# A change to a kernel

A Trainium2 kernel in raw Bass. Each change is traced through the code before it is run; then its result is given, and at the end why.

## The inputs

From the reference program:

~~~python
D_MODEL = 1024
BATCH = 1
SEQ = 128
DEPTH = 2
DEC_BATCH = 1
DEC_SEQ = 128
PAST_LEN = 128
GRID_W = 64
N_EVEN = (DEPTH + 1) // 2
N_ODD = DEPTH // 2
A_WIDTH = D_MODEL // 2
A_HEAD = 64
A_HEADS = A_WIDTH // A_HEAD
DECAY_LORA = 64
ICLR_LORA = 64
GATE_LORA = 128
GN_EPS = 64e-5
B_WIDTH = D_MODEL - A_WIDTH
CONV_W = 31
A_COLS = 3 * A_WIDTH + 2 * DECAY_LORA + 2 * ICLR_LORA + GATE_LORA
A_SPLITS = (A_WIDTH, 2 * A_WIDTH, 3 * A_WIDTH, 3 * A_WIDTH + 2 * DECAY_LORA,
            3 * A_WIDTH + 2 * DECAY_LORA + 2 * ICLR_LORA)
EVEN_IN = A_COLS + 2 * B_WIDTH
C_HEAD = 64
C_HEADS = D_MODEL // (2 * C_HEAD)
C_INNER = C_HEADS * 2 * C_HEAD
ROPE_BASE = 10000.0
RMS_EPS = 1e-5
N_GROUPS = 4
EXPERTS_PER_GROUP = 8
N_EXPERTS = N_GROUPS * EXPERTS_PER_GROUP
TOP_K_INNER = 2
EXPERT_FF = 256
LN_EPS = 1e-5
DEEPNORM_ALPHA = (2 * DEPTH) ** 0.25
DEEPNORM_BETA = (8 * DEPTH) ** -0.25
F32 = jnp.float32
kernel_name = 'hybrid_rwkv7_conformer_diffattn_hmoe_dit_step'
~~~

The reference program's inputs, by name, type and shape:

~~~text
x_prompt: float32 [1, 128, 1024]
x_sample: float32 [1, 128, 1024]
state_wkv: float32 [1, 1, 2, 8, 64, 64]
cache_k: float32 [1, 1, 128, 8, 128]
cache_v: float32 [1, 1, 128, 8, 128]
c: float32 [1, 1024]
c_ctx: float32 [1024]
mod_w: float32 [2, 1024, 6144]
mod_b: float32 [2, 6144]
ln1_g: float32 [2, 1024]
ln1_b: float32 [2, 1024]
ln2_g: float32 [2, 1024]
ln2_b: float32 [2, 1024]
ev_in_w: float32 [1, 1024, 2944]
ev_pw_b: float32 [1, 1024]
ev_ts_mu: float32 [1, 1920]
ev_w0: float32 [1, 2, 512]
ev_w_up: float32 [1, 2, 64, 512]
ev_a0: float32 [1, 2, 512]
ev_a_up: float32 [1, 2, 64, 512]
ev_g_up: float32 [1, 128, 512]
ev_k_k: float32 [1, 512]
ev_k_a: float32 [1, 512]
ev_r_k: float32 [1, 8, 64]
ev_gn_g: float32 [1, 512]
ev_gn_b: float32 [1, 512]
ev_dw_w: float32 [1, 31, 512]
ev_dw_b: float32 [1, 512]
ev_cln_g: float32 [1, 512]
ev_cln_b: float32 [1, 512]
ev_out_w: float32 [1, 1024, 1024]
od_in_w: float32 [1, 1024, 3072]
od_lq1: float32 [1, 64]
od_lk1: float32 [1, 64]
od_lq2: float32 [1, 64]
od_lk2: float32 [1, 64]
od_subln_g: float32 [1, 128]
od_out_w: float32 [1, 1024, 1024]
rg_w: float32 [2, 1024, 4]
rg_b: float32 [2, 4]
re_w: float32 [2, 1024, 32]
re_b: float32 [2, 32]
ffn_w_gate: float32 [2, 32, 1024, 256]
ffn_w_up: float32 [2, 32, 1024, 256]
ffn_w_down: float32 [2, 32, 256, 1024]
~~~

## The kernel

This version passes the check below. Parts that the changes do not touch are left out, as marked.

~~~python
from contextlib import ExitStack
import numpy as np
import concourse.bass as bass
from concourse import mybir
F32 = mybir.dt.float32
I32 = mybir.dt.int32
ALU = mybir.AluOpType
ACT = mybir.ActivationFunctionType
AX = mybir.AxisListType.X
P = 128
D = 1024
KT = D // P
T = 128
NS = 2
H = 8
HD = 64
AW = 512
AT = AW // P
# ... lines 19 to 23 left out
ALPHA = 4 ** 0.25
# ... lines 25 to 29 left out
MAXS = 12
MINS = 2 * NS * T // (CH * NC)
# ... lines 32 to 66 left out
    return c
def rope_tables():
    nf = HD // 4
    inv = ROPE_BASE ** (-np.arange(nf, dtype=np.float64) / nf)
    tok = np.arange(T)
    pos = np.stack([tok // GRID_W, tok % GRID_W], 1)
    ang = pos[:, :, None] * inv[None, None, :]
    return np.stack([np.cos(ang), np.sin(ang)], 1).reshape(T, 4 * nf).astype(np.float32)
class Banks:
    def __init__(self, ps, banks, filled, drained):
        self.ps, self.banks, self.filled, self.drained = ps, banks, filled, drained
        self.no, self.by, self.nth, self.order = {}, {}, {}, []
        self.count = {e: 0 for e in drained}
        self.seen = {}
    def add(self, key, by):
        assert key not in self.no, key
        self.no[key] = len(self.order)
        self.order.append(key)
        self.by[key] = by
        self.count[by] += 1
# ... lines 87 to 92 stand in the diff
            old = self.order[n]
            pe.wait_ge(self.drained[self.by[old]], self.nth[old])
    def wait_filled(self, eng, key):
        eng.wait_ge(self.filled, self.no[key] + 1)
    def drained_by(self, ins, key):
        by = self.by[key]
        self.seen[by] = self.seen.get(by, 0) + 1
        assert self.seen[by] == self.nth[key], key
        ins.then_inc(self.drained[by], 1)
    def wait_drained(self, eng, key):
        eng.wait_ge(self.drained[self.by[key]], self.nth[key])
def copy3(eng, BK, key, hT, s, k0):
    BK.wait_filled(eng, key)
    dst = hT[:, k0:k0 + 4, s * T:(s + 1) * T]
    src = BK.bank(key).rearrange("p (k n) -> p k n", k=4)
    if BK.by[key] == "act":
        BK.drained_by(eng.activation(dst, src, ACT.Copy), key)
    else:
        BK.drained_by(eng.tensor_copy(dst, src), key)
class Steps:
    def __init__(self, eng, sem):
        self.eng, self.sem, self.n = eng, sem, 0
    def inc(self, ins):
        self.n += 1
        ins.then_inc(self.sem, 1)
        return self.n
    def wait(self, n=None):
        self.eng.wait_ge(self.sem, self.n if n is None else n)
    def link(self, ins):
        self.inc(ins)
        self.wait()
# ... lines 124 to 127 left out
def build(nc, a, o):
    ctx = ExitStack()
    sems = {}
    def S(name):
        if name not in sems:
            sems[name] = ctx.enter_context(nc.semaphore(name))
        return sems[name]
    arena = ctx.enter_context(nc.sbuf_tensor("arena", [P, ARENA], F32))
    meta = ctx.enter_context(nc.sbuf_tensor("meta", [1, 1, M_ALL], I32))
    ps = ctx.enter_context(nc.psum_tensor("ps", [P, 8, 512], F32))
# ... lines 138 to 157 left out
    lnp = view(lnp_at, 2 * D, "p (g n) -> p g n", g=2)
# ... lines 159 to 167 left out
    def sv(at, n, pattern=None, **sizes):
        assert at + n <= SCR, (at + n, SCR)
        return view(scr + at, n, pattern, **sizes)
# ... lines 171 to 177 left out
    BK = Banks(ps, [0, 1, 2, 3, 4, 5], filled, {"act": S("drained_act"), "dve": S("drained_dve"),
                                              "exp": S("drained_exp"), "gate": S("drained_gate")})
    chunks = []
    def chunk(name, src, cols, last):
        chunks.append((name, src, cols, last))
    for c in range(4):
        chunk(("mod", 0, c), a["mod_w"][0, c], 512, ("mod", 0, c))
    for c in range(6):
        n = min(4, 23 - 4 * c) * P
        last = 4 * c + n // P - 1
        key = ("pa", last) if last < NPA else ("pb", (last - NPA - 1) // 2 if (last - NPA) % 2 else (last - NPA) // 2)
        src = a["ev_in_w"][:, c * 4096:c * 4096 + 8 * n]
        chunk(("evin", c), src, n, key)
# ... lines 191 to 199 left out
    for c in range(6):
        chunk(("odin", c), a["od_in_w"][c], 512, ("qkv", 1, c))
# ... lines 202 to 208 left out
    def slot(name):
        i = at_chunk[name]
        cols = chunks[i][2]
        v = sv(PRE + ASIDE[name], 4096) if name in ASIDE else ring[:, turn[i] % 3, :]
        return v[:, 0:8 * cols].rearrange("p (k n) -> p k n", k=KT)
# ... lines 214 to 219 left out
    def load_chunk(sp, i):
        name, src, cols, _ = chunks[i]
        if name in ASIDE:
            sp.dma_start(sv(PRE + ASIDE[name], 8 * cols), src).then_inc(S("loaded_" + "_".join(map(str, name))), 16)
# ... lines 224 to 227 left out
        sp.dma_start(ring[:, r % 3, 0:8 * cols], src).then_inc(ring_ld[r % 3], 16)
# ... lines 229 to 240 left out
    for s in range(NS):
        for h2 in range(2):
            BK.add(("xT", "m0", s, h2), "act" if h2 == 0 else "dve")
# ... lines 244 to 247 left out
    for key in PROJECTION:
# ... lines 249 to 298 left out
    for key in WKV:
# ... lines 300 to 337 left out
    def plan_moe(l):
        for s in range(NS):
            for h2 in range(2):
                BK.add(("xT", f"e{l}", s, h2), "act" if s == 0 or h2 == 0 else "dve")
# ... lines 342 to 348 left out
    for s in range(NS):
        for h2 in range(2):
            BK.add(("xT", "m1", s, h2), "act" if s == 0 or h2 == 0 else "dve")
        BK.add(("qkv", s, 0), "act")
    for c in range(1, 6):
        for s in range(NS):
            BK.add(("qkv", s, c), "act")
    for h2 in range(2):
# ... lines 357 to 380 left out
    for key in ATT:
# ... lines 382 to 412 left out
    OB = sv(12032, 1024, "p (s n) -> p s n", s=NS)
    VT = sv(13056, 1024, "p (s n) -> p s n", s=NS)
# ... lines 415 to 435 left out
    bns = small[:, 112:144]
    lns = small[:, 144:160]
    zl = sv(0, 2048, "p (s n) -> p s n", s=NS)
    QKV = sv(0, 6144, "p (s n) -> p s n", s=NS)
    QR = sv(6144, 2048, "p (q n) -> p q n", q=2)
# ... lines 441 to 444 left out
    CV = sv(15360, 1024)
    CK = sv(16384, 1024)
    PB = [sv(at, 1024, "p (z m n) -> p z m n", z=2, m=2) for at in (17408, 18432, 23936)]
    AB = sv(19456, 1024, "p (b m n) -> p b m n", b=2, m=2)
    ATb = sv(20480, 1024, "p (b n) -> p b n", b=2)
    OO = sv(21504, 2048, "p (s n) -> p s n", s=NS)
    t1k = sv(8192, 1024)
    subg = sv(23552, 128)
    lqk = sv(23680, 256, "p (g n) -> p g n", g=4)
    lam = small[:, 160:168]
    sm1 = small[:, 168:232].rearrange("p (n c) -> p n c", c=16)
    inv = small[:, 264:296].rearrange("p (n c) -> p n c", c=4)
    zl1 = sv(6144, 2048, "p (s n) -> p s n", s=NS)
    assert turn[FIRST_OF_1] % 3 == 2
    EW = sv(0, 4 * 6144, "p (b n) -> p b n", b=4)
    er = ring_at
    def ev(at, n, pattern=None, **sizes):
        assert at + n <= 8192
        return view(er + at, n, pattern, **sizes)
    hb = ev(0, 2048, "p (s n) -> p s n", s=NS)
    xg = ev(2048, 1024, "p (k n) -> p k n", k=KT)
    ysb = ev(3072, 1024)
    zm = ev(3072, 2048, "p (s n) -> p s n", s=NS)
    sel = ev(5120, 256, "p (s n) -> p s n", s=NS)
    gsel = ev(5376, 512, "p (c s n) -> p c s n", c=2, s=NS)
    hid = ev(5888, 512, "p (c n) -> p c n", c=2)
    tH, tG = ev(6400, 256), ev(6656, 256)
    rw = ev(6912, 288, "p (k n) -> p k n", k=KT)
    rb = ev(7200, 36)
    rt_ = ev(7240, 952)
    R_LG, R_A, R_OHG, R_EX, R_T4, R_EIN, R_O1, R_O2, R_OH, R_NB, R_CMP, R_SL, R_ZERO, R_S, R_P1 = (
        0, 72, 80, 88, 96, 160, 176, 192, 208, 272, 400, 448, 512, 640, 704)
    R_P2, R_T, R_KV = 768, 832, 896
    GU = [(0, 2048), (2048, 4096)]
    DN = (4096, 6144)
    gates_hbm = nc.dram_tensor("gate_rows", (4, NS, D), F32, kind="Internal").ap()
    block = ctx.enter_context(nc.Block())
    def norm_no(l, w, s):
        return (l * 2 + w) * 2 + s
    def bias_at(n):
        return mbias3 if n == 3 else mbias[:, n % 3, :]
    def bias_dma(eng, n):
        l, c = MOD_ORDER[n]
        eng.dma_start(bias_at(n)[0:2, :], a["mod_b"][l:l + 1, c * 512:(c + 1) * 512].partition_broadcast(2))\
            .then_inc(S(f"ld_mbias{n % 3}" if n >= 4 else "ld_mbias_first"), 16)
    @block.sync
    def _(sp):
# ... lines 492 to 513 left out
        for l in range(2):
            BK.wait_filled(sp, ("mix", l, 1, 1))
            sp.dma_start(rw, a["r_w"][l].rearrange("p (k n) -> p k n", k=KT)).then_inc(S("ld_rw"), 16)
            sp.wait_ge(S("x_new"), norm_no(l, 0, 1) + 1)
# ... lines 518 to 530 left out
                load("gu1", *GU[1], c, first[c])
            for c in range(NC):
                load("down", *DN, c, first[c])
            steps = sp.value_load(meta[0:1, 0, 0:1], min_val=MINS, max_val=MAXS)
            with sp.Fori(1, steps) as it:
                expert = [sp.value_load(meta[0:1, 0, bass.ds(it * NC + (c + M_EID), 1)], min_val=0, max_val=NE - 1)
                          for c in range(NC)]
                fresh = [sp.value_load(meta[0:1, 0, bass.ds(it * NC + (c + M_LOAD), 1)], min_val=0, max_val=1)
                         for c in range(NC)]
                for h in range(2):
                    sp.wait_ge(S(f"gu{h}_done{l}"), it + 1)
                    for c in range(NC):
                        load(f"gu{h}", *GU[h], c, expert[c], cond=fresh[c])
                sp.wait_ge(S(f"down{l}"), it * 2 + 2)
                for c in range(NC):
                    load("down", *DN, c, expert[c], cond=fresh[c])
            if l == 0:
                sp.wait_ge(S("x_new"), norm_no(0, 1, 1) + 1)
                sp.dma_start(CK, a["cache_k"]).then_inc(S("ld_cache"), 16)
                sp.dma_start(CV, a["cache_v"]).then_inc(S("ld_cache"), 16)
# ... lines 551 to 559 stand in the diff
            BK.wait_drained(pool, MODS[n - 3])
            bias_dma(pool, n)
        pool.memset(raw, 0.0).then_inc(S("zeroed"), 1)
        pool.memset(glu, 0.0).then_inc(S("zeroed"), 1)
        pool.dma_start(w0b, a["ev_w0"].partition_broadcast(P)).then_inc(S("ld_w0"), 16)
        pool.dma_start(rope, a["rope"]).then_inc(S("ld_rope"), 16)
        for n in range(4, 7):
            bias_load(n)
        own = Steps(pool, S("pool_steps"))
        flat = lambda v: v.rearrange("p t n -> p (t n)")
        pool.wait_ge(S("keys"), 2)
        own.link(nc.gpsimd.tensor_tensor(flat(prod), flat(KZ[:, 0]), flat(KZ[:, 1]), ALU.add))
        for t in range(AT):
            own.inc(nc.gpsimd.tensor_scalar(prod[:, t, :], prod[:, t, :], vec[:, V_RK + t:V_RK + t + 1], None, ALU.mult))
        own.wait()
        nc.gpsimd.tensor_tensor(flat(prod), flat(prod), flat(R_), ALU.mult).then_inc(S("prod"), 1)
        pool.wait_ge(S("ops"), 8)
        pool.wait_ge(S("prod"), 1)
        BK.wait_filled(pool, ("V", 1))
        pool.dma_start(cln, a["ev_cln"].partition_broadcast(P)).then_inc(S("ld_cln"), 16)
        pool.dma_start(gnp, a["ev_gn"].partition_broadcast(P)).then_inc(S("ld_gn"), 16)
        states = 0
        for n, (l, c) in enumerate(MOD_ORDER[7:], 7):
            bias_load(n)
            while states < 4 and BK.no[("st", states)] < BK.no[("mod", l, c)]:
# ... lines 585 to 590 left out
        def ln_load(l, w):
# ... lines 592 to 595 left out
            else:
                pool.wait_ge(S("x_new"), 2 * n)
            pool.dma_start(lnp, a["ln"][n].partition_broadcast(P)).then_inc(S("ld_ln"), 16)
# ... lines 599 to 614 left out
        for l in range(2):
# ... lines 616 to 620 left out
            if l == 0:
                pool.wait_ge(S("sums_read"), NS)
# ... lines 623 to 627 left out
                BK.wait_drained(pool, ("qkv", 0, 3))
                pool.dma_start(o["cache_k"], QKV[:, 0, D:2 * D]).then_inc(S("cache_out"), 16)
                BK.wait_drained(pool, ("qkv", 0, 5))
# ... lines 631 to 634 left out
    def _(pe):
        def mod(l, c):
# ... lines 637 to 640 left out
            for k in range(KT):
                q = 32 * (k % 4)
                mm = pe.matmul(bank[q:q + 32, :], cond[:, k, :], w[:, k, :], start=(k < 4), stop=(k >= 4),
                               skip_group_check=True)
# ... lines 645 to 663 left out
        def transposes(key, tiles):
            BK.wait_free(pe, key)
            bank = BK.bank(key)
            for n, t in enumerate(tiles):
                mm = pe.transpose(bank[:, n * P:(n + 1) * P], t, ident)
            mm.then_inc(filled, 1)
        def x_transposes(tag):
            for s in range(NS):
                for h2 in range(2):
                    transposes(("xT", tag, s, h2), [x[:, s, (4 * h2 + n) * P:(4 * h2 + n + 1) * P] for n in range(4)])
        def wait_hT(tag):
            for h2 in range(2):
                BK.wait_drained(pe, ("xT", tag, 1, h2))
# ... lines 677 to 688 left out
        def out_tiles_0(s, h2):
            pe.wait_ge(S("mixed_a" if h2 == 0 else "mixed_b"), 2 * s + 2 if h2 == 0 else s + 1)
            src = VT if h2 == 0 else OB
            transposes(("oT", 0, s, h2), [src[:, s, t * P:(t + 1) * P] for t in range(AT)])
        def first_piece(i):
            if i == 0:
                pe.wait_ge(S("y_read"), 2)
# ... lines 696 to 698 left out
            for k in (2 * i, 2 * i + 1):
                mm = pe.matmul(ps[:, 6, :], hT[:, k, 0:T], slot(("out", 0, 0))[:, k, :], start=(k == 0), stop=(k == KT - 1))
# ... lines 701 to 710 left out
        for key in PROJECTION:
# ... lines 712 to 841 left out
        def wkv_start(u, half):
            s, z, q = UNITS[u]
            for i in (half, half + 2):
                b, t, h = 64 * half, 2 * q + i // 2, 4 * q + i
                mm = pe.matmul(ps[:, 6 + s, h * HD:(h + 1) * HD], OPS[b:b + 64, z, t, s, 1, :], S0[b:b + 64, z, t, :],
                               start=False, stop=False, skip_group_check=True)
            return mm
        def wkv_known(u):
            s, z, q = UNITS[u]
            if (z, q) == (1, 1):
                pe.wait_ge(S("y_read"), 2 * s + 1)
            for i in range(4):
                h = 4 * q + i
                pe.matmul(ps[:, 6 + s, h * HD:(h + 1) * HD], MAT[:, q, i, 3, :], VT[:, s, h * HD:(h + 1) * HD],
                          start=(z == 0 and h == 0), stop=False, skip_group_check=True)
# ... lines 857 to 859 left out
        def wkv_out(u):
# ... lines 861 to 865 left out
            for i in range(4):
                h = 4 * q + i
                mm = pe.matmul(ps[:, 6 + s, h * HD:(h + 1) * HD], MAT[:, q, i, 1, :], LX[:, q, LEVELS % 2, i, P:P + HD],
                               start=False, stop=(z == 1), skip_group_check=True)
# ... lines 870 to 895 left out
        for key in WKV:
# ... lines 897 to 933 left out
        def moe(l):
            for s in range(NS):
                pe.wait_ge(S("x_new"), norm_no(l, 0, s) + 1)
                for h2 in range(2):
                    transposes(("xT", f"e{l}", s, h2), [x[:, s, (4 * h2 + n) * P:(4 * h2 + n + 1) * P] for n in range(4)])
                for h2 in range(2):
                    BK.wait_drained(pe, ("xT", f"e{l}", s, h2))
# ... lines 941 to 965 left out
            key = ("eid", l)
            BK.wait_free(pe, key)
            pe.wait_ge(S("ended"), l + 1)
            pe.matmul(BK.bank(key)[0:1, 0:40], ones[0:32, 0:1], rt_[0:32, R_CMP:R_CMP + 40], start=True, stop=True)\
                .then_inc(filled, 1)
            for h in range(2):
                pe.sem_inc(S(f"gu{h}_done{l}"), 1)
            pe.sem_inc(S(f"down{l}"), 2)
            BK.wait_drained(pe, ("eid", l))
            BK.wait_drained(pe, ("hb", l, 1, 1))
            pe.wait_ge(S("zero"), l + 1)
            for n in range(4):
                pe.matmul(ps[:, n, :], rt_[:, R_ZERO:R_ZERO + P], cst[:, 0:512], start=True, stop=False,
                          skip_group_check=True)
            def gather(n):
                pe.wait_ge(S(f"selected{l}"), n + 1)
                for k in range(KT):
                    for s in range(NS):
                        mm = pe.matmul(ps[:, 4 + k // 4, (k % 4) * P:(k % 4 + 1) * P], hb[:, s, k * P:(k + 1) * P],
# ... lines 985 to 997 stand in the diff
            pe.wait_ge(S(f"meta{l}"), 1)
            steps = pe.value_load(meta[0:1, 0, 0:1], min_val=1, max_val=MAXS)
            with pe.Fori(0, steps) as n:
                pe.wait_ge(S(f"xg_act{l}"), n + 1)
                pe.wait_ge(S(f"xg_dve{l}"), n + 1)
                for h in range(2):
                    pe.wait_ge(S(f"gu{h}_loaded{l}"), n * 64 + 64)
                    for k in range(4 * h, 4 * h + 4):
                        for c in range(NC):
                            mm = pe.matmul(ps[32 * c:32 * c + 32, 6, :], xg[:, k, 32 * c:32 * c + 32],
                                           EW[:, c, k * 512:(k + 1) * 512],
                                           start=(k == 0), stop=(k == KT - 1), skip_group_check=True)
                    mm.then_inc(S(f"gu{h}_done{l}"), 1)
                pe.wait_ge(S(f"y_read{l}"), n + 1)
                pe.wait_ge(S(f"y_read_dve{l}"), n + 1)
                gather(n + 1)
                pe.wait_ge(S(f"gates{l}"), n + 1)
                pe.wait_ge(S(f"tG{l}"), n + 1)
                for s in range(NS):
                    pe.transpose(ps[:, 7, (2 + s) * P:(3 + s) * P], gsel[:, 0, s, :], ident)
                pe.wait_ge(S(f"hid{l}"), n + 1)
                for f in range(2):
                    mm = pe.transpose(ps[:, 7, f * P:(f + 1) * P], hid[:, 1, f * P:(f + 1) * P], ident)
                mm.then_inc(S(f"turned{l}"), 1)
                scatter(n - 1).then_inc(S(f"scattered{l}"), 1)
                pe.wait_ge(S(f"tH{l}"), n + 1)
                pe.wait_ge(S(f"xg_act{l}"), n + 2)
                pe.wait_ge(S(f"xg_dve{l}"), n + 2)
                pe.wait_ge(S(f"down_loaded{l}"), n * 64 + 64)
                for half in range(2):
                    for f in range(2):
                        for c in range(NC):
                            w = EW[:, c, 4096 + f * D + half * 512:4096 + f * D + half * 512 + 512]
                            mm = pe.matmul(ps[32 * c:32 * c + 32, 4 + half, :],
                                           tH[:, f * P + 32 * c:f * P + 32 * c + 32], w,
# ... lines 1033 to 1056 stand in the diff
        pe.wait_ge(S("ld_cache"), 32)
        for h2 in range(2):
            transposes(("cT1", h2), [CK[:, (4 * h2 + n) * P:(4 * h2 + n + 1) * P] for n in range(4)])
        for s in range(NS):
            for q in range(2):
                if s == 0:
                    BK.wait_drained(pe, ("qkv", 0, 2 * q + 1))
                else:
                    pe.wait_ge(S("roped"), q + 1)
                src = QKV[:, 0, q * D:(q + 1) * D] if s == 0 else QR[:, q, :]
                for h2 in range(2):
                    transposes(("qkT", s, q, h2), [src[:, (4 * h2 + n) * P:(4 * h2 + n + 1) * P] for n in range(4)])
        def out_tiles(s, h2):
            pe.wait_ge(S("attended"), 2 * s + h2 + 1)
            transposes(("oT", 1, s, h2), [OO[:, s, (4 * h2 + n) * P:(4 * h2 + n + 1) * P] for n in range(4)])
        def scores(n):
            s, hp = PAIRS1[n]
            BK.wait_drained(pe, ("qkT", s, 1, hp // 2))
            for z in range(2):
                BK.wait_free(pe, ("sc", s, hp, z))
# ... lines 1077 to 1111 left out
        for key in ATT:
# ... lines 1113 to 1131 left out
    def _(act):
        A = nc.scalar.activation
        own = Steps(act, S("act_steps"))
# ... lines 1135 to 1137 left out
        def copy(key, out, n=512):
# ... lines 1139 to 1147 left out
        def rsqrt(out, src, ready, n, done):
            act.wait_ge(S(ready), n)
            own.link(A(out, src, ACT.Ln))
# ... lines 1151 to 1159 left out
        for s in range(NS):
            modulated(("xT", "m0", s, 0), s, 0, 0, 0)
# ... lines 1162 to 1201 left out
        def decays(z, t):
            bank = take(("cum", z, t))
            act.wait_ge(S("centres"), z * AT + t + 1)
            for s in range(NS):
                own.inc(A(FG[:, 0, z, t, s, :], bank[:, s * 130:s * 130 + 129], ACT.Exp, bias=cb[:, 0, z, t, s:s + 1]))
                ins = A(FG[:, 1, z, t, s, :], bank[:, s * 130:s * 130 + 129], ACT.Exp,
                        bias=cb[:, 1, z, t, s:s + 1], scale=-1.0)
                if s == 0:
                    own.inc(ins)
# ... lines 1211 to 1249 left out
        def wkv_rhs(u):
            for half in range(2):
                key = ("rhs", u, half)
                src = take(key)[:, 0:2 * HD].rearrange("p (i n) -> p i n", i=2)
                BK.drained_by(A(LX[:, UNITS[u][2], 0, half::2, P:P + HD], src, ACT.Copy), key)
# ... lines 1255 to 1262 left out
        for key in WKV:
# ... lines 1264 to 1288 left out
        def norm_rsqrt(l, w, s):
            n = norm_no(l, w, s)
            rsqrt(lns[:, 8 + s:9 + s], lns[:, 4 + s:5 + s], "ln_var", n + 1, "ln_rstd")
        copy3(act, BK, ("oT", 0, 1, 0), hT, 1, 0)
        def moe(l):
            norm_rsqrt(l, 0, 0)
            for h2 in range(2):
                modulated(("xT", f"e{l}", 0, h2), 0, 4 * h2, l, 3)
# ... lines 1297 to 1299 left out
            modulated(("xT", f"e{l}", 1, 0), 1, 0, l, 3)
# ... lines 1301 to 1307 left out
            steps = act.value_load(meta[0:1, 0, 0:1], min_val=1, max_val=MAXS)
            act.sem_inc(S(f"y_read{l}"), 1)
            def gathered(n):
                act.wait_ge(S(f"gathered{l}"), n * 2 + 1)
                A(xg[:, 0:4, :].rearrange("p k n -> p (k n)"), ps[:, 4, :], ACT.Copy).then_inc(S(f"xg_act{l}"), 1)
            gathered(0)
            with act.Fori(0, steps) as n:
                act.wait_ge(S(f"gu1_done{l}"), n + 2)
                A(hid[:, 0, :], ps[:, 6, 0:256], ACT.Exp, scale=-1.0).then_inc(S(f"gate_exp{l}"), 1)
                gathered(n + 1)
                act.wait_ge(S(f"turned{l}"), n + 1)
                A(tH, ps[:, 7, 0:256], ACT.Copy).then_inc(S(f"tH{l}"), 1)
                act.wait_ge(S(f"scattered{l}"), n + 1)
                A(tG, ps[:, 7, 256:512], ACT.Copy).then_inc(S(f"tG{l}"), 1)
                act.wait_ge(S(f"down{l}"), n * 2 + 3)
                A(ysb[:, 0:512], ps[:, 4, :], ACT.Copy).then_inc(S(f"y_read{l}"), 1)
            norm_rsqrt(l, 1, 0)
            if l == 0:
                for h2 in range(2):
                    modulated(("xT", "m1", 0, h2), 0, 4 * h2, 1, 0)
            norm_rsqrt(l, 1, 1)
        moe(0)
        copy(("qkv", 0, 0), QKV[:, 0, 0:512])
        modulated(("xT", "m1", 1, 0), 1, 0, 1, 0)
        copy(("qkv", 1, 0), QKV[:, 1, 0:512])
        for c in range(1, 6):
            for s in range(NS):
                copy(("qkv", s, c), QKV[:, s, c * 512:(c + 1) * 512])
# ... lines 1336 to 1339 left out
        for h2 in range(2):
            keys_out(("cT1", h2), KTs[:, 4 * h2:4 * h2 + 4, 0:P])
        for s in range(NS):
            for q in range(2):
                for h2 in range(2):
                    hs = slice(4 * h2, 4 * h2 + 4)
                    dst = QT[:, s, hs, :] if q == 0 else (KTp[:, hs, :] if s == 0 else KTs[:, hs, P:2 * P])
                    keys_out(("qkT", s, q, h2), dst)
        def exps(n):
            s, hp = PAIRS1[n]
            nk = T * (s + 1)
            for z in range(2):
# ... lines 1352 to 1355 left out
                for m in range(2):
# ... lines 1357 to 1359 left out
                    if m == 0:
                        own.inc(ins)
# ... lines 1362 to 1382 left out
    def _(dve):
        V = nc.vector
        TT, TS, STT = V.tensor_tensor, V.tensor_scalar, V.scalar_tensor_tensor
        own = Steps(dve, S("dve_steps"))
# ... lines 1387 to 1390 left out
        def sig(ins, name):
            ins.then_inc(S(name), 1)
# ... lines 1393 to 1403 left out
        def fold(l, c):
            part = c // 2
            if c % 2 and part not in (2, 5):
                key = ("modT", l, part)
                src = take(key)[:, 0:16]
                dst = modT[:, l, part].rearrange("p k s -> p (k s)")
                BK.drained_by(TS(dst, src, 1.0 if part in (1, 4) else 0.0, None, ALU.add), key)
        def modulated(key, s, k0, l, part):
            bank = take(key)
            BK.wait_drained(dve, ("modT", l, part + 1))
            for n in range(4):
                k = k0 + n
                ins = TS(hT[:, k, s * T:(s + 1) * T], bank[:, n * P:(n + 1) * P], modT[:, l, part + 1, k, s:s + 1],
                         modT[:, l, part, k, s:s + 1], ALU.mult, ALU.add)
            BK.drained_by(ins, key)
        def gated_half(l, w, s, z, half, src):
            if half == 0:
                dve.wait_ge(S(f"ld_gbc{s}"), 16 * (2 * l + w + 1))
            ins = TT(z[:, s, half * 512:(half + 1) * 512], gbc[:, s, half * 512:(half + 1) * 512], src, ALU.mult)
            if (l, w, s, half) == (0, 0, 0, 0):
                own.link(ins)
            elif w == 0:
# ... lines 1426 to 1450 stand in the diff
        dve.wait_ge(S("cond_exp"), 1)
        cw = condw[:, 0:16]
        own.link(TS(cw, cw, 1.0, None, ALU.add))
        own.link(V.reciprocal(condw[:, 16:32], cw))
        own.link(V.memset(cond, 0.0))
        pairs = lambda at: condw[:, at:at + 16].rearrange("p (k s) -> p k s", s=NS)
        sig(TT(cond[:, :, 0:NS], pairs(32), pairs(16), ALU.mult), "cond")
        for c in range(2):
            mod(0, c)
            fold(0, c)
        dve.wait_ge(S("ld_vec"), 16)
        own.inc(TS(nvec[:, 0:15], vec[:, V_MU:V_MU + 15], -1.0, 1.0, ALU.mult, ALU.add))
        own.inc(TS(nvec[:, 15:30], vec[:, V_MU:V_MU + 15], 0.5, None, ALU.mult))
        own.inc(TS(nvec[:, 30:38], vec[:, V_A0:V_A0 + 8], -1.0, None, ALU.mult))
        own.inc(TS(nvec[:, 38:46], vec[:, V_PW:V_PW + 8], -1.0, None, ALU.mult))
        sig(TS(nvec[:, 46:50], vec[:, V_KA:V_KA + 4], -1.0, 1.0, ALU.mult, ALU.add), "vecs")
        dve.wait_ge(S("vecs"), 1)
        for c in range(2, 4):
            mod(0, c)
            fold(0, c)
        for s in range(NS):
            modulated(("xT", "m0", s, 1), s, 4, 0, 0)
        def shifted(i):
# ... lines 1474 to 1477 left out
            sig(STT(PA[:, i, :], nbr[:, i % 2, :], nvec[:, m:m + 1], PA[:, i, :], ALU.mult, ALU.add), "shifted")
            if i == 6:
                dve.wait_ge(S("lora_exp"), 2)
                for q in (0, 2):
                    own.link(TS(PA[:, q, :], PA[:, q, :], 1.0, None, ALU.add))
                    if q == 0:
                        own.link(V.reciprocal(PA[:, 0, :], PA[:, 0, :]))
                        sig(TS(PA[:, 0, :], PA[:, 0, :], 2.0, -1.0, ALU.mult, ALU.add), "lora")
                    else:
                        sig(V.reciprocal(PA[:, 2, :], PA[:, 2, :]), "lora")
                dve.wait_ge(S("shifted"), 7)
                for t in range(AT):
                    ins = TS(KK[:, t, :], K_[:, t, :], vec[:, V_KK + t:V_KK + t + 1], None, ALU.mult)
                    if t < AT - 1:
                        own.inc(ins)
                sig(ins, "kk")
        def gate_one(t):
            dve.wait_ge(S("eg"), t + 1)
            sig(TS(eg[:, t, :], eg[:, t, :], EXP_MAX, 1.0, ALU.min, ALU.add), "eg_one")
        def gated(t):
# ... lines 1498 to 1500 left out
            ins = STT(glu[:, t, :, PADC:PADC + T], bank[:, 0:256].rearrange("p (s n) -> p s n", s=NS),
# ... lines 1502 to 1505 left out
        def decay(n):
            s, z = n // 2, n % 2
            dve.wait_ge(S("lw_exp"), n + 1)
            sig(TS(lw[:, s, z, :], lw[:, s, z, :], EXP_MAX, 1.0, ALU.min, ALU.add), "lw_one")
        def learning_rate(z):
            BK.wait_drained(dve, ("a", z, 1))
            az = Ab[:, z].rearrange("p t n -> p (t n)")
            sig(TS(az, az, EXP_MAX, 1.0, ALU.min, ALU.add), "a_one")
        def centres(z):
            for t in range(AT):
                bank = take(("cum", z, t))
                mid = bank[:, 0:260].rearrange("p (s n) -> p s n", s=NS)[:, :, 64:65].rearrange("p s n -> p (s n)")
                own.inc(TS(cb[:, 0, z, t, :], mid, -1.0, None, ALU.mult))
                sig(TS(cb[:, 1, z, t, :], mid, 1.0, None, ALU.mult), "centres")
        flat = lambda v: v.rearrange("p t n -> p (t n)")
        def keys(z):
            dve.wait_ge(S("a_sig"), z + 1)
            for t in range(AT):
                own.inc(TS(KZ[:, z, t, :], Ab[:, z, t, :], vec[:, V_KA + t:V_KA + t + 1], nvec[:, 46 + t:47 + t],
                           ALU.mult, ALU.add))
            own.wait()
            sig(TT(flat(KZ[:, z]), flat(KZ[:, z]), flat(K_), ALU.mult), "keys")
            dve.wait_ge(S("keys"), z + 1)
            own.link(STT(flat(Ab[:, z]), flat(KK), -1.0, flat(Ab[:, z]), ALU.mult, ALU.mult))
# ... lines 1530 to 1551 left out
        own.link(STT(flat(KK), flat(KK), float(2 ** 16), sq, ALU.mult, ALU.mult))
# ... lines 1553 to 1561 left out
        def operands(z):
            BK.wait_drained(dve, ("cum", z, 3))
            for s in range(NS):
                f, at0 = (1, 0) if (z == 0) == (s == 1) else (0, 128)
                own.inc(V.tensor_copy(fsc[:, z, :, s], FG[:, f, z, :, s, at0]))
            BK.wait_filled(dve, ("cum", 1, 3))
            up, dn = ((0, slice(1, 129)), (1, slice(1, 129))) if z == 0 else ((1, slice(0, 128)), (0, slice(0, 128)))
            pre = (0, slice(0, 128)) if z == 0 else (1, slice(1, 129))
            for c, (src, (f, r)) in enumerate([(KK, pre), (R_, up), (Ab[:, z], dn), (KZ[:, z], dn)]):
                out = OPS[:, z, :, :, c, :].rearrange("p t s n -> p (t s) n")
                sig(TT(out, src.rearrange("p t (s n) -> p (t s) n", s=NS),
# ... lines 1573 to 1580 left out
        def start_states():
            dve.wait_ge(S("ld_s0"), 16)
            for z in range(2):
                for t in range(AT):
                    ins = TS(S0[:, z, t, :], S0[:, z, t, :], fsc[:, z, t, 1:2], None, ALU.mult)
                    if (z, t) != (1, 3):
                        own.inc(ins)
            sig(ins, "s0")
# ... lines 1589 to 1592 left out
        def conv(n):
            for _ in range(n):
# ... lines 1595 to 1597 left out
                src, w = glu[:, t, :, j:j + T], vec[:, V_DW + j * AT + t:V_DW + j * AT + t + 1]
                out = CONV[:, t, :].rearrange("p (s n) -> p s n", s=NS)
                if j == 0:
                    ins = TS(out, src, w, vec[:, V_DB + t:V_DB + t + 1], ALU.mult, ALU.add)
                else:
                    dve.wait_ge(S("conv"), taps[0] - AT + 1)
                    ins = STT(out, src, w, out, ALU.mult, ALU.add)
                sig(ins, "conv")
# ... lines 1606 to 1617 left out
        def group_norm(s, q, part):
            at = slice(256 * q, 256 * q + 256)
# ... lines 1620 to 1622 left out
            y, t, bank = yb[:, at], tb[:, at], ps[:, 6 + s, at]
            if part == 0:
# ... lines 1625 to 1628 left out
                sig(TT(four(y), four(bank), by(0), ALU.subtract), "y_read")
            elif part == 1:
                dve.wait_ge(S("y_read"), 2 * s + q + 1)
                own.link(TT(t, y, y, ALU.mult))
                own.link(V.tensor_reduce(eight(24), four(t), AX, ALU.add))
                sig(TS(eight(8), eight(24), 1.0 / HD, GN_EPS, ALU.mult, ALU.add), "gn_var")
            else:
# ... lines 1636 to 1640 left out
                sig(TT(VT[:, s, at], y, scaled[s][:, 1, at], ALU.add), "mixed_a")
        def cln_stats(s):
            bank = take(("cT", s))
            own.link(V.bn_stats(bns[:, 12:18], bank))
            own.link(V.bn_aggr(st8[:, 36 + 2 * s:38 + 2 * s], bns[:, 12:18].rearrange("p (n c) -> p n c", c=6)))
            sig(TS(st8[:, 34 + s:35 + s], st8[:, 37 + 2 * s:38 + 2 * s], LN_EPS, None, ALU.add), "cln_var")
            BK.drained_by(V.tensor_copy(OB[:, s, :], bank), ("cT", s))
            if s == 1:
                own.wait()
                sig(V.memset(small[:, 240:242], 0.0), "conv_read")
        def cln_norm(s):
# ... lines 1652 to 1654 left out
            own.link(STT(y, y, st8[:, 36 + 2 * s:37 + 2 * s], cln[:, 0, :], ALU.subtract, ALU.mult))
            dve.wait_ge(S("cln_rstd"), s + 1)
            own.link(STT(y, y, st8[:, 32 + s:33 + s], cln[:, 1, :], ALU.mult, ALU.add))
            sig(TS(sigb[s], y, -80.0, None, ALU.max), "cln_y")
        def cln_silu(s):
# ... lines 1660 to 1662 left out
            sig(TT(OB[:, s, :], OB[:, s, :], sigb[s], ALU.mult), "mixed_b")
# ... lines 1664 to 1677 left out
        def wkv_level(u, j):
# ... lines 1679 to 1684 left out
            if j < LEVELS - 2:
                for a2 in range(2):
                    key = ("LX", u, j, a2)
                    src = take(key)[:, 0:384].rearrange("p (i n) -> p i n", i=2)
                    pair = slice(2 * a2, 2 * a2 + 2)
                    own.inc(V.tensor_copy(new[:, pair, 0:P], src[:, :, 0:P]))
                    BK.drained_by(TT(new[:, pair, P:P + HD], src[:, :, P:P + HD], now[:, pair, P:P + HD], ALU.add), key)
# ... lines 1692 to 1695 left out
        def finals(z):
            if z == 1:
                BK.wait_filled(dve, ("fT", 0, 1))
            for t in range(AT):
                for c in range(2):
                    ins = TS(fint[:, t, c, :], OPS[:, z, t, 0, 2 + c, :], fsc[:, z, t, 0:1], None, ALU.mult)
                    if (t, c) != (AT - 1, 1):
                        own.inc(ins)
            sig(ins, "fin")
        for key in WKV:
# ... lines 1706 to 1737 left out
        gated_half(0, 0, 0, zl, 0, ps[:, 6, :])
        group_norm(1, 1, 2)
        gated_half(0, 0, 0, zl, 1, take(("mix", 0, 0, 1)))
        layer_norm(0, 0, 0, zl)
        layer_norm(0, 0, 1, zl, lambda half: take(("mix", 0, 1, half)))
        def moe(l):
# ... lines 1744 to 1746 left out
            for s in range(NS):
                if s == 1:
                    modulated(("xT", f"e{l}", 1, 1), 1, 4, l, 3)
# ... lines 1750 to 1755 left out
            def first_max(v, n, best, onehot, at_iota):
                own.link(V.tensor_reduce(two(best), v, AX, ALU.max))
                own.link(TT(onehot, v, bc2(best, n), ALU.is_equal))
                own.link(STT(onehot, onehot, -1000.0, row(at_iota, n), ALU.mult, ALU.add))
# ... lines 1760 to 1765 left out
            sig(TT(ex, lg[:, :, 0:4], bc2(0, 4), ALU.subtract), "routed1")
            t4 = rv(R_T4, 64)
            for s in range(NS):
                own.inc(TT(t4[:, s * 32:(s + 1) * 32].rearrange("p (g e) -> p g e", g=NG),
                           lg[:, s, 4:36].rearrange("p (g e) -> p g e", g=NG),
                           ohg[:, s, :].rearrange("p (g o) -> p g o", o=1).broadcast_to([P, NG, EPG]), ALU.mult))
            own.wait()
            ein = rv(R_EIN, 16, "p (s n) -> p s n", s=NS)
            for s in range(NS):
                own.inc(V.tensor_reduce(ein[:, s, :], t4[:, s * 32:(s + 1) * 32].rearrange("p (g e) -> p e g", g=NG), AX, ALU.add))
            own.wait()
            o1, o2 = rv(R_O1, 16, "p (s n) -> p s n", s=NS), rv(R_O2, 16, "p (s n) -> p s n", s=NS)
            first_max(ein, 8, 2, o1, C_G4 + 4)
            own.link(STT(ein, o1, -1e30, ein, ALU.mult, ALU.add))
            first_max(ein, 8, 4, o2, C_G4 + 4)
            sig(TT(two(16), two(4), two(2), ALU.subtract), "routed2")
            P1, P2 = rv(R_P1, 64), rv(R_P2, 64)
            for dst, oh in ((P1, o1), (P2, o2)):
                for s in range(NS):
                    own.inc(TT(dst[:, s * 32:(s + 1) * 32].rearrange("p (g e) -> p g e", g=NG),
                               ohg[:, s, :].rearrange("p (g o) -> p g o", o=1).broadcast_to([P, NG, EPG]),
                               oh[:, s, :].rearrange("p (o e) -> p o e", o=1).broadcast_to([P, NG, EPG]), ALU.mult))
            own.wait()
            sig(TT(rv(R_OH, 64), P1, P2, ALU.add), "chosen")
            own.link(V.memset(rv(R_ZERO, P), 0.0))
            sig(V.memset(sc[:, 60:62], 0.0), "zero")
# ... lines 1792 to 1803 left out
            sig(TS(rt_[0:32, R_NB:R_NB + P], ones[0:32, :], sc[0:32, 33:34], None, ALU.mult), "nchunks")
# ... lines 1805 to 1807 left out
            own.inc(V.tensor_copy(sc[0:32, 41:42], bank[0:32, 64:65]))
            own.inc(TS(sc[:, 49:50], bank[:, 32:33], 1.0, None, ALU.subtract))
# ... lines 1810 to 1815 left out
            own.link(STT(kv.rearrange("p (i c) -> p i c", c=NC), col_no, sc[0:32, 48:49], step_no, ALU.mult, ALU.add))
            sig(TS(rt_[0:32, R_CMP:R_CMP + NC * MAXS], kv, sc[0:32, 49:50], sc[0:32, 41:42], ALU.min, ALU.is_ge), "ended")
            own.inc(V.tensor_copy(meta[0:1, 0, 0:1], sc[0:1, 48:49]))
            own.inc(TS(sc[:, 52:55], cst[:, C_G4 + 13:C_G4 + 16], sc[:, 48:49], None, ALU.mult))
            own.inc(TS(sc[:, 50:51], sc[:, 48:49], -float(P), float(CH), ALU.mult, ALU.add))
            own.link(TS(rv(R_T, 32), bank[:, 0:32], float(CH), None, ALU.mult))
            for s in range(NS):
                ins = TT(slot_of[:, s * 32:(s + 1) * 32], slot_of[:, s * 32:(s + 1) * 32], rv(R_T, 32), ALU.add)
                if s == 0:
                    own.inc(ins)
# ... lines 1826 to 1829 left out
            own.inc(V.tensor_copy(meta[0:1, 0, M_EID:M_EID + NC * MAXS], eid))
# ... lines 1831 to 1834 left out
            sig(V.memset(sc[:, 62:64], 0.0), f"meta{l}")
# ... lines 1836 to 1844 left out
            own.link(STT(col, chunk, sc[:, 53:54], col, ALU.is_ge, ALU.add))
            own.link(STT(col, chunk, sc[:, 54:55], col, ALU.is_ge, ALU.add))
            own.link(STT(at, chunk, float(P - CH), at, ALU.mult, ALU.add))
            own.link(STT(at, col, sc[:, 50:51], at, ALU.mult, ALU.add))
            steps = dve.value_load(meta[0:1, 0, 0:1], min_val=1, max_val=MAXS)
# ... lines 1850 to 1853 left out
            def choose(n, m):
# ... lines 1855 to 1857 left out
                for s in range(NS):
                    ins = STT(sel[:, s, :], iota, sc[:, 44 + s:45 + s], sel[:, s, :], ALU.is_equal, ALU.add)
# ... lines 1860 to 1874 left out
            def gathered(n):
                dve.wait_ge(S(f"gathered{l}"), n * 2 + 2)
                V.tensor_copy(xg[:, 4:8, :].rearrange("p k n -> p (k n)"), ps[:, 5, :]).then_inc(S(f"xg_dve{l}"), 1)
            V.memset(tG, 0.0).then_inc(S(f"tG{l}"), 1)
            V.memset(ysb, 0.0).then_inc(S(f"y_read_dve{l}"), 1)
            choose(0, 0)
            gates(0, 3)
            gathered(0)
            choose(1, 8)
            with dve.Fori(0, steps) as n:
                dve.wait_ge(S(f"gate_exp{l}"), n + 1)
                V.tensor_scalar(hid[:, 0, :], hid[:, 0, :], 1.0, None, ALU.add).then_inc(S(f"dve_hid{l}"), 1)
                dve.wait_ge(S(f"dve_hid{l}"), n * 3 + 1)
                V.reciprocal(hid[:, 0, :], hid[:, 0, :]).then_inc(S(f"dve_hid{l}"), 1)
                dve.wait_ge(S(f"dve_hid{l}"), n * 3 + 2)
                TT(hid[:, 0, :], hid[:, 0, :], ps[:, 6, 0:256], ALU.mult).then_inc(S(f"dve_hid{l}"), 1)
                dve.wait_ge(S(f"dve_hid{l}"), n * 3 + 3)
                TT(hid[:, 1, :], hid[:, 0, :], ps[:, 6, 256:512], ALU.mult).then_inc(S(f"hid{l}"), 1)
                gathered(n + 1)
                dve.wait_ge(S(f"turned{l}"), n + 1)
                gates(n + 1, n * 8 + 11)
# ... lines 1896 to 1904 stand in the diff
        for q in range(2):
            own.link(TT(lqk[:, 2 * q, :], lqk[:, 2 * q, :], lqk[:, 2 * q + 1, :], ALU.mult))
            ins = V.tensor_reduce(lam[:, q:q + 1], lqk[:, 2 * q, :], AX, ALU.add)
            if q == 0:
                own.inc(ins)
        sig(ins, "lam_dot")
        dve.wait_ge(S("ld_rope"), 16)
        def halves(v):
            v = v.rearrange("p (h a b f) -> p h a b f", h=16, a=2, b=2)
            return v[:, :, :, 0, :], v[:, :, :, 1, :]
        cosb = rope[:, 0:32].rearrange("p (o a f) -> p o a f", o=1, a=2).broadcast_to([P, 16, 2, 16])
        sinb = rope[:, 32:64].rearrange("p (o a f) -> p o a f", o=1, a=2).broadcast_to([P, 16, 2, 16])
        rv4 = [rt[:, q, :].rearrange("p (h a f) -> p h a f", h=16, a=2) for q in range(4)]
        for q in range(2):
            BK.wait_drained(dve, ("qkv", 1, 2 * q + 1))
            x1, x2 = halves(QKV[:, 1, q * D:(q + 1) * D])
            y1, y2 = halves(QR[:, q, :])
            if q == 1:
                dve.wait_ge(S("roped"), 1)
            own.inc(TT(rv4[0], x1, cosb, ALU.mult))
            own.inc(TT(rv4[1], x2, sinb, ALU.mult))
            own.inc(TT(rv4[2], x1, sinb, ALU.mult))
            own.inc(TT(rv4[3], x2, cosb, ALU.mult))
            own.wait()
            own.inc(TT(y1, rv4[0], rv4[1], ALU.subtract))
            sig(TT(y2, rv4[2], rv4[3], ALU.add), "roped")
# ... lines 1931 to 1933 left out
        def head_norm_stats(s, g):
# ... lines 1935 to 1937 left out
            sig(TS(st8[:, 8 + c:12 + c], st8[:, 24 + c:28 + c], 1.0 / P, RMS_EPS, ALU.mult, ALU.add), "at_var")
        def head_norm(s, g):
# ... lines 1940 to 1944 left out
            sig(STT(o3, o3, 1.0 - LAM_INIT, sg, ALU.mult, ALU.mult), "attended")
        def maxima(n):
# ... lines 1947 to 1949 left out
            for z in range(2):
                bank = take(("sc", s, hp, z))
                own.inc(V.tensor_reduce(q[:, 2 * z:2 * z + 2], bank.rearrange("p (m n) -> p m n", m=2)[:, :, 0:nk],
                                        AX, ALU.max))
            for z in range(2):
                own.wait(own.n - 1 + z)
                sig(TS(q[:, 4 + 2 * z:6 + 2 * z], q[:, 2 * z:2 * z + 2], -HD ** -0.5, None, ALU.mult), "smax")
        def combine(n):
# ... lines 1958 to 1961 left out
            own.link(STT(q[:, 14:16], q[:, 8:10], lam[:, 5:6], inv[:, n, 2:4], ALU.mult, ALU.mult))
            if n >= 2:
                BK.wait_filled(dve, ("aT",) + PAIRS1[n - 2])
            for m in range(2):
                sig(STT(AB[:, b, m, 0:nk], pb[:, 1, m, 0:nk], q[:, 14 + m:15 + m], pb[:, 0, m, 0:nk],
# ... lines 1967 to 1987 left out
        gated_half(1, 0, 0, zl1, 0, take(("mix", 1, 0, 0)))
        take_values(6)
        head_norm(1, 1)
        gated_half(1, 0, 0, zl1, 1, take(("mix", 1, 0, 1)))
        copy3(dve, BK, ("oT", 1, 1, 1), hT, 1, 4)
        layer_norm(1, 0, 0, zl1)
        layer_norm(1, 0, 1, zl1, lambda half: take(("mix", 1, 1, half)))
        moe(1)
    ctx.close()
def kernel(**inputs):
# ... lines 1998 to 2003 left out
    ev = a["ev_in_w"][0]
    evc = np.concatenate([ev[:, t * P:(t + 1) * P] for t in TILES], 1)
# ... lines 2006 to 2036 left out
    ins = {k[3:]: nc.dram_tensor(k, v.shape, F32, kind="ExternalInput").ap() for k, v in arrays.items()}
# ... lines 2038 to 2043 left out
~~~

## The check

Each version is built for the chip and then run in the instruction-level simulator with its race detector on. The run must end, and the outputs must be finite and agree with the reference within bounds. A version can fail by a data race, a semaphore race, a deadlock, NaN or inf, wrong values, a read of memory that it has not written, or a refusal by the build. The simulator fills memory that was never written with NaN and refuses most reads of bytes that still belong to an earlier tile.

## Change 1, to the kernel above

~~~diff
--- before.py
+++ after.py
@@ -87,6 +87,8 @@
         self.nth[key] = self.count[by]
     def bank(self, key):
         return self.ps[:, self.banks[self.no[key] % len(self.banks)], :]
+    def place(self, key):
+        return self.banks[self.no[key] % len(self.banks)]
     def wait_free(self, pe, key):
         n = self.no[key] - len(self.banks)
         if n >= 0:
@@ -551,9 +553,11 @@
                 for i in range(FIRST_OF_1 + 1, len(chunks)):
                     load_chunk(sp, i)
         for s in range(NS):
-            sp.wait_ge(S("x_new"), norm_no(1, 1, s) + 1)
-            sp.dma_start(o["y"][s], x[:, s, :]).then_inc(S("y_out"), 16)
-        sp.wait_ge(S("y_out"), 32)
+            for half in range(2):
+                cols = slice(half * 512, (half + 1) * 512)
+                sp.wait_ge(S("x_part") if half == 0 else S("x_new"), NS + s + 1 if half == 0 else norm_no(1, 1, s) + 1)
+                sp.dma_start(o["y"][s][:, cols], x[:, s, cols]).then_inc(S("y_out"), 16)
+        sp.wait_ge(S("y_out"), 64)
     @block.gpsimd
     def _(pool):
         def bias_load(n):
@@ -985,13 +989,13 @@
                                        sel[:, s, :], start=(s == 0), stop=(s == 1))
                     if k % 4 == 3:
                         mm.then_inc(S(f"gathered{l}"), 1)
-            def scatter(n, last=False):
+            def scatter(n):
                 pe.wait_ge(S(f"y_read{l}"), n + 2)
                 pe.wait_ge(S(f"y_read_dve{l}"), n + 2)
                 for s in range(NS):
                     for half in range(2):
                         mm = pe.matmul(ps[:, 2 * s + half, :], tG[:, s * P:(s + 1) * P],
-                                       ysb[:, half * 512:(half + 1) * 512], start=False, stop=last,
+                                       ysb[:, half * 512:(half + 1) * 512], start=False, stop=False,
                                        skip_group_check=True)
                 return mm
             gather(0)
@@ -1033,24 +1037,33 @@
                                            start=(f == 0), stop=(f == 1), skip_group_check=True)
                     mm.then_inc(S(f"down{l}"), 1)
             pe.wait_ge(S(f"tG{l}"), steps + 1)
-            scatter(steps - 1, last=True).then_inc(S("summed"), 1)
+            for half in range(2):
+                pe.wait_ge(S(f"{('y_read', 'y_read_dve')[half]}{l}"), steps + 1)
+                for s in range(NS):
+                    pe.matmul(ps[:, 2 * s + half, :], tG[:, s * P:(s + 1) * P], ysb[:, half * 512:(half + 1) * 512],
+                              start=False, stop=True, skip_group_check=True).then_inc(S("summed"), 1)
         moe(0)
+        def sums_free(key):
+            if BK.place(key) < 2 * NS:
+                pe.wait_ge(S("sums_read"), BK.place(key) // 2 + 1)
         def project_in(s, c):
             key = ("qkv", s, c)
             wait_chunk(pe, ("odin", c))
             BK.wait_free(pe, key)
             for k in range(KT):
+                if c == 0 and k % 4 == 0:
+                    BK.wait_drained(pe, ("xT", "m1", s, k // 4))
                 mm = pe.matmul(BK.bank(key), hT[:, k, s * T:(s + 1) * T], slot(("odin", c))[:, k, :],
                                start=(k == 0), stop=(k == KT - 1))
             mm.then_inc(filled, 1)
+        for s in range(NS):
+            for h2 in range(2):
+                pe.wait_ge(S("x_part") if h2 == 0 else S("x_new"), s + 1 if h2 == 0 else norm_no(0, 1, s) + 1)
+                sums_free(("xT", "m1", s, h2))
+                transposes(("xT", "m1", s, h2), [x[:, s, (4 * h2 + n) * P:(4 * h2 + n + 1) * P] for n in range(4)])
+            sums_free(("qkv", s, 0))
+            project_in(s, 0)
         pe.wait_ge(S("sums_read"), NS)
-        for s in range(NS):
-            pe.wait_ge(S("x_new"), norm_no(0, 1, s) + 1)
-            for h2 in range(2):
-                transposes(("xT", "m1", s, h2), [x[:, s, (4 * h2 + n) * P:(4 * h2 + n + 1) * P] for n in range(4)])
-            for h2 in range(2):
-                BK.wait_drained(pe, ("xT", "m1", s, h2))
-            project_in(s, 0)
         for c in range(1, 6):
             for s in range(NS):
                 project_in(s, c)
@@ -1426,25 +1439,33 @@
                 BK.drained_by(ins, ("mix", l, s, half))
                 BK.wait_drained(dve, ("mix", l, s, half))
             elif half == 0:
-                own.inc(ins)
+                own.link(ins)
             else:
                 sig(ins, "sums_read")
                 dve.wait_ge(S("sums_read"), l * NS + s + 1)
-                own.wait()
         def layer_norm(l, w, s, z, src=None):
             n = norm_no(l, w, s)
-            for half in range(2 if src else 0):
-                gated_half(l, w, s, z, half, src(half))
-            own.link(STT(z[:, s, :], x[:, s, :], ALPHA, z[:, s, :], ALU.mult, ALU.add))
             for half in range(2):
-                own.inc(V.bn_stats(bns[:, half * 6:half * 6 + 6], z[:, s, half * 512:(half + 1) * 512]))
+                cols = slice(half * 512, (half + 1) * 512)
+                if src:
+                    gated_half(l, w, s, z, half, src(half))
+                own.link(STT(z[:, s, cols], x[:, s, cols], ALPHA, z[:, s, cols], ALU.mult, ALU.add))
+                own.inc(V.bn_stats(bns[:, half * 6:half * 6 + 6], z[:, s, cols]))
             own.wait()
             own.link(V.bn_aggr(lns[:, 0:2], bns[:, 0:12].rearrange("p (n c) -> p n c", c=6)))
             sig(TS(lns[:, 4 + s:5 + s], lns[:, 1:2], LN_EPS, None, ALU.add), "ln_var")
             dve.wait_ge(S("ld_ln"), 16 * (l * 2 + w + 1))
             own.link(STT(z[:, s, :], z[:, s, :], lns[:, 0:1], lnp[:, 0, :], ALU.subtract, ALU.mult))
             dve.wait_ge(S("ln_rstd"), n + 1)
-            sig(STT(x[:, s, :], z[:, s, :], lns[:, 8 + s:9 + s], lnp[:, 1, :], ALU.mult, ALU.add), "x_new")
+            if w == 1:
+                for half in range(2):
+                    cols = slice(half * 512, (half + 1) * 512)
+                    sig(STT(x[:, s, cols], z[:, s, cols], lns[:, 8 + s:9 + s], lnp[:, 1, cols], ALU.mult, ALU.add),
+                        "x_part" if half == 0 else "x_new")
+                    if half == 0:
+                        dve.wait_ge(S("x_part"), l * NS + s + 1)
+            else:
+                sig(STT(x[:, s, :], z[:, s, :], lns[:, 8 + s:9 + s], lnp[:, 1, :], ALU.mult, ALU.add), "x_new")
             dve.wait_ge(S("x_new"), n + 1)
         V.memset(mbias3, 0.0).then_inc(S("mbias_zero"), 1)
         V.memset(mbias, 0.0).then_inc(S("mbias_zero"), 1)
@@ -1896,9 +1917,11 @@
                 choose(n + 2, n * 8 + 16)
                 dve.wait_ge(S(f"down{l}"), n * 2 + 4)
                 V.tensor_copy(ysb[:, 512:1024], ps[:, 5, :]).then_inc(S(f"y_read_dve{l}"), 1)
-            dve.wait_ge(S("summed"), l + 1)
+            def sum_half(s, half):
+                dve.wait_ge(S("summed"), 2 * NS * l + NS * half + s + 1)
+                return ps[:, 2 * s + half, :]
             for s in range(NS):
-                layer_norm(l, 1, s, zm, lambda half: ps[:, 2 * s + half, :])
+                layer_norm(l, 1, s, zm, lambda half: sum_half(s, half))
         moe(0)
         modulated(("xT", "m1", 1, 1), 1, 4, 1, 0)
         dve.wait_ge(S("ld_sub"), 32)
~~~

### Trace

**Step 1. Hunks in order.**
- `place(key)`: new helper, returns a bank number for a key.
- SP output: `y` goes out in 512-column halves; waits on `x_part` for half 0 and `x_new` for half 1; `y_out` total 64.
- `scatter`: loses `last`; `stop=False` always.
- Final scatter: order is now half outside, s inside; `y_read`/`y_read_dve` waits split by half; `summed` incremented per matmul, 4 per layer. Banks 0..3, `tG`, `ysb`.
- `sums_free`, `project_in`, and layer-1 transposes: finer waits on `sums_read`, `x_part`, and drained `xT`.
- `gated_half`: `own.link` on half 0, and the final `own.wait()` is gone.
- `layer_norm`: gating, residual and `bn_stats` by half; for w=1, x is written by halves with `x_part`/`x_new`.
- `sum_half`: waits `summed >= 2*NS*l + NS*half + s + 1`, returns bank `2*s + half`.

**Step 2. SP output counts.** Each w=1 norm signals `x_part` once: l=0 gives 1, 2; l=1 gives 3, 4. SP waits `NS + s + 1`, which is 3, then 4. `x_new` is waited at `norm_no(1,1,s)+1`, 7 then 8. Four DMAs of 16 give 64. Half 0 of x is complete at `x_part`, and the later DVE write covers only columns 512..1023. This closes on the disjoint `cols`.

**Step 3. Final scatter producers.** `y_read` gets 1 from `act.sem_inc` and one per trip: `steps + 1`. `y_read_dve` gets 1 from the `ysb` memset and one per trip: also `steps + 1`. ACT writes `ysb[:, 0:512]` and DVE writes `ysb[:, 512:1024]`, so each half waits for its own writer. `tG` reaches `steps + 1` likewise. The old `scatter(steps - 1)` waited `n + 2 = steps + 1`, the same number. The inputs are ready.

**Step 4. `summed` numbering.** PE issues (half 0, s 0), (half 0, s 1), (half 1, s 0), (half 1, s 1), so l=0 counts are 1, 2, 3, 4. `sum_half(0,0)` waits 1, `sum_half(0,1)` waits 3, `sum_half(1,0)` waits 2, `sum_half(1,1)` waits 4; l=1 adds 4. The Trainium skill's TensorE page states that matmuls complete in program order, so each count names its matmul.

**Step 5. PSUM collisions in that window.** After count 1 DVE reads bank 0 while PE writes bank 2, then 1, then 3. After count 3 DVE reads bank 1 while PE writes bank 3. The PSUM page makes the conflict per bank and quadrant; these banks differ. No bank conflict here.

**Step 6. What does DVE write after count 1?** Is the destination free? `layer_norm(l, 1, s, zm, ...)` with s=0, half=0 calls `gated_half`, whose first instruction is `TT(z[:, s, half * 512:(half + 1) * 512], gbc..., src, ALU.mult)`. Here z is `zm = ev(3072, 2048, "p (s n) -> p s n", s=NS)`, so `zm[:, 0, 0:512]` occupies ev columns 3072..3583.

`ysb = ev(3072, 1024)`, so `ysb[:, 0:512]` is ev columns 3072..3583: the same bytes.

The PE matmul for (half 0, s 1), which raises `summed` to 2, takes `ysb[:, half * 512:(half + 1) * 512]`, that is `ysb[:, 0:512]`, as its moving operand. DVE has waited only for `summed >= 1`, which is the first matmul. Nothing in `src(half)` asks for 2.

The other wait before the write is `dve.wait_ge(S(f"ld_gbc{s}"), 16 * (2 * l + w + 1))`, for a gate-row DMA. Lines around the pool's gate loads are left out, but a DMA of gate rows is printed nowhere as following the second matmul. DVE's earlier waits, down to `down{l}` at `n*2 + 4` and its own `ysb` copy, all precede the final scatter. So the write to columns 3072..3583 and the PE read of them are unordered.

Formerly a single increment on the last of four matmuls covered every read of `ysb` before any `zm` write. That cover is what the split removes.

**Step 7. The second half.** At s=0, half=1 DVE waits for count 3 and writes `zm[:, 0, 512:1024]`, ev 3584..4095, which is `ysb[:, 512:1024]`. The matmul (half 1, s 1), count 4, still reads it. The same fault, a second time in each layer. For s=1, `zm[:, 1, :]` starts at 4096, past `ysb`; those writes are clean.

**Step 8. Would values also go wrong?** The second matmul follows the first immediately on PE, while DVE must first see the semaphore, so the data may come out right in time. The ordering is absent in either case, and the race detector judges by ordering.

**Step 9. `sums_free`.** Bank place 0 or 1 waits `sums_read >= 1`, place 2 or 3 waits 2. Banks 0, 1 belong to s=0 sums, 2, 3 to s=1. `sums_read` is signalled on half 1, and half 0 was linked before it on DVE, so both banks are read. Could waiting for 2 deadlock? ACT's `norm_rsqrt(l, 1, 1)` follows the s=0 `modulated` copies, which need PE transposes; but DVE signals the second `sums_read` before it waits for that `ln_rstd`. No cycle. Places 4 and 5 were last read by the `ysb` copies, which PE waited for at `steps + 1`.

**Step 10. `project_in` and transposes.** With c=0, k=0 and k=4 wait for `("xT","m1",s,0)` and `(...,1)`, which are exactly the drained halves of `hT` read next. `x_part` at s+1 covers x columns 0..511, used by h2=0; `x_new` covers the rest.

**Step 11. `layer_norm` on DVE.** Half 0 is linked, then the STT is linked, then `bn_stats`; half 1 repeats on other columns. `own.wait()` covers both statistics before `bn_aggr`. For w=0 the `BK.wait_drained` orders the gating result, except for (0, 0, 0, 0), where `own.link` does; for w=1 half 1 the `sums_read` wait does. Each STT has at most SBUF tensor inputs, and the gating TT has a single PSUM input. Nothing wrong here.

**Step 12. Weighing.** The counts, banks and deadlock questions close. The alias of `zm[:, 0, :]` with `ysb` does not: the DVE write after `summed` 1 is unordered against the PE read that ends at `summed` 2, in layer 0 already, on every schedule. It is forecast that the race detector reports a data race in SBUF between the DVE gating multiply and the scatter matmul of s=1.

Verdict before the run: it fails with a data race (chance of passing: 4 in 100).

### Result

The version failed with a data race.

~~~text
RaceCondition: Single-core race (core 0)
WRITE(arena) without proper synchronization with prior op READ(arena) which is PE instruction #1855, but this WRITE is only synchronized with PE instructions through #1854.
Prior Instruction I-3272 :  PE Matmult out=[dt.float32@ps_set+1024:[[4096, 128], [1, 512]]] in=[dt.float32@arena_set+17469:[[53056, 128], [1, 512]], dt.float32@arena_set+21181:[[53056, 128], [1, 128]]] start_tensor_calc=False stop_tensor_calc=True tile_size=(128, 128) tile_position=(0, 0)  update:S[summed]++1
Current Instruction I-6209 : DVE TensorTensor wait:S[ld_gbc0]>=32 out=[dt.float32@arena_set+17469:[[53056, 128], [1, 512]]] in=[dt.float32@arena_set+9421:[[53056, 128], [1, 512]], dt.float32@ps_set:[[4096, 128], [1, 512]]] op=AluOpType.mult  update:S[dve_steps]++1
~~~

## Trying a fix

Steps 6 and 7 found it: DVE I-6209 writes `arena_set+17469`, which PE I-3272 (#1855, `ps_set+1024`, bank 2) reads; the wait covers #1854. Each half of `zm[:, 0, :]` must wait for both matmuls reading that `ysb` half. Changing `sum_half`'s count supplies this without moving buffers.

~~~diff
--- before.py
+++ after.py
@@ -1919,5 +1919,5 @@
                 V.tensor_copy(ysb[:, 512:1024], ps[:, 5, :]).then_inc(S(f"y_read_dve{l}"), 1)
             def sum_half(s, half):
-                dve.wait_ge(S("summed"), 2 * NS * l + NS * half + s + 1)
+                dve.wait_ge(S("summed"), 2 * NS * l + NS * (half + 1))
                 return ps[:, 2 * s + half, :]
             for s in range(NS):
~~~

DVE now waits for `summed` 2 and 4 in layer 0, 6 and 8 in layer 1, so both reads of each `ysb` half precede the aliased write. PE supplies exactly four increments per layer before anything that depends on these norms, so no deadlock follows. While DVE reads bank 0, PE writes banks 1 and 3. The remaining risk is a fault in the finer `sums_read`, `x_part` or `hT` waits, or in a left-out line, that this race hid. Chance of passing: 88 in 100.

The patched version passed the check.

The run confirms that `summed` 2 and 4 in layer 0, 6 and 8 in layer 1, cure the race; the patched version was not run on a chip. For s=1 the counts equal those of the change, so no order is added there. Given up is the overlap of DVE's s=0 gating with the s=1 matmul of the same half; the halves stay. The other hunks passed only together, so none is proven alone.

## Why change 1 failed

A write must be ordered after every earlier read of the same bytes, and a count covers only the matmuls up to the one that raises it. The race detector applies the rule, and the Trainium skill's architecture overview calls unsynced concurrent access to the same memory a real hazard, so a chip is exposed too. Before the change, one increment on the last of the four matmuls protected these lines.

The trace in hindsight. The forecast that the version fails was right, and step 6 decided it. It rested partly on left-out gate loads; the message settles that doubt, since the DVE write carries the `ld_gbc0` wait and still lacks the order.

Step 8's timing, where the data "may come out right in time", is a guess that no run shows.

Step 7's second write was not reported separately. The patched version closes it as well, because s=0, half 1 now waits for the matmul of count 4.

To carry over. When one completion count covering several matmuls is split into one count per matmul, check every buffer that the early waiter writes against the operands that the later matmuls still read, following views that share the same columns.
